# A change to a kernel

A Trainium2 kernel in raw Bass. Each change is traced through the code before it is run; then its result is given, and at the end why.

## The inputs

From the reference program:

~~~python
D_MODEL = 1024
BATCH = 1
SEQ = 1024
DEPTH = 2
DEC_BATCH = 8
DEC_SEQ = 1
PAST_LEN = 8192
PAGE_SIZE = 128
N_EVEN = (DEPTH + 1) // 2
N_ODD = DEPTH // 2
S5_WIDTH = D_MODEL // 2
S5_GROUP = 16
S5_GROUPS = S5_WIDTH // S5_GROUP
S5_STATE = 64
MLA_HEADS = 16
MLA_NOPE = 64
MLA_ROPE = 32
MLA_V = 64
MLA_Q_LORA = 384
MLA_KV_LORA = 256
MLA_THETA = 10000.0
MLA_SCALE = 1.0 / math.sqrt(MLA_NOPE + MLA_ROPE)
SWA_HEADS = 16
SWA_KV_HEADS = 4
SWA_HD = 64
SWA_GQ = SWA_HEADS // SWA_KV_HEADS
WINDOW = 128
ROT_DIM = SWA_HD // 4
ROPE_THETA = 500000.0
SWA_SCALE = 1.0 / math.sqrt(SWA_HD)
D_FF = 2816
CONV_W = 3
EPS = 1e-6
NEG = -1e30
Q_BLOCK = 128
EVEN_IN = S5_WIDTH + MLA_Q_LORA + MLA_KV_LORA + MLA_ROPE
EVEN_MIX = S5_WIDTH + MLA_HEADS * MLA_V
ODD_IN = (SWA_HEADS + 2 * SWA_KV_HEADS) * SWA_HD
ODD_MIX = SWA_HEADS * SWA_HD
kernel_name = 'hybrid_s5_mla_swa_convffn_step'
~~~

The reference program's inputs, by name, type and shape:

~~~text
x_prompt: float32 [1, 1024, 1024]
x_sample: float32 [8, 1, 1024]
page_table: int32 [8, 64]
state_s5_re: float32 [1, 8, 32, 64]
state_s5_im: float32 [1, 8, 32, 64]
cache_mla_ckv: float32 [1, 640, 128, 256]
cache_mla_krope: float32 [1, 640, 128, 32]
cache_swa_k: float32 [1, 8, 128, 4, 64]
cache_swa_v: float32 [1, 8, 128, 4, 64]
state_ffn_conv: float32 [2, 8, 2, 2816]
norm_mix: float32 [2, 1024]
norm_ffn: float32 [2, 1024]
final_norm: float32 [1024]
e_w_in: float32 [1, 1024, 1184]
e_s5_lam_re: float32 [1, 32, 64]
e_s5_lam_im: float32 [1, 32, 64]
e_s5_log_dt: float32 [1, 32]
e_s5_b_re: float32 [1, 32, 64, 16]
e_s5_b_im: float32 [1, 32, 64, 16]
e_s5_c_re: float32 [1, 32, 16, 64]
e_s5_c_im: float32 [1, 32, 16, 64]
e_s5_d: float32 [1, 512]
e_s5_w_glu: float32 [1, 512, 512]
e_s5_b_glu: float32 [1, 512]
e_q_norm: float32 [1, 384]
e_w_uq: float32 [1, 384, 16, 96]
e_kv_norm: float32 [1, 256]
e_w_uk: float32 [1, 256, 16, 64]
e_w_uv: float32 [1, 256, 16, 64]
e_w_out: float32 [1, 1536, 1024]
o_w_in: float32 [1, 1024, 1536]
o_sinks: float32 [1, 16]
o_w_out: float32 [1, 1024, 1024]
f_w_gate: float32 [2, 1024, 2816]
f_w_up: float32 [2, 1024, 2816]
f_conv_w: float32 [2, 3, 2816]
f_conv_b: float32 [2, 2816]
f_w_down: float32 [2, 2816, 1024]
~~~

## The kernel

This version passes the check below. Parts that the changes do not touch are left out, as marked.

~~~python
import math
from contextlib import ExitStack
import numpy as np
import concourse.bass as bass
from concourse import mybir
F32 = mybir.dt.float32
F32R = mybir.dt.float32r
I32 = mybir.dt.int32
ALU = mybir.AluOpType
ACT = mybir.ActivationFunctionType
AX = mybir.AxisListType.X
P = 128
D = 1024
KD = D // P
T = 1024
NS = 8
NT = T + NS
TT = NT // 3
# ... lines 19 to 47 left out
    def link(self, ins):
        self.mark(ins)
        self.settle()
# ... lines 51 to 56 left out
class Slabs:
    def __init__(self, nc, sb, sem, ones):
        self.nc, self.ones = nc, ones
        self.raw = sb("slab_raw", [P, 2, KD, P])
# ... lines 61 to 68 left out
        self.rows = 0
# ... lines 70 to 73 left out
    def load(self, sp, s, n, kc, src):
        sp.wait_ge(self.split_done[s], n + 1)
        sp.dma_start(self.raw[:, s, 0:kc, :], src).then_inc(self.raw_in[s], 16)
    def high(self, act, s, n, kc, rows):
        act.wait_ge(self.raw_in[s], (n + rows) * 16 + 16)
        act.wait_ge(self.mm_done[s], n + 1)
        self.nc.scalar.copy(self.hi[:, s, 0:kc, :], self.raw[:, s, 0:kc, :]).then_inc(self.hi_done[s], 1)
    def low(self, pool, s, n, kc):
        pool.wait_ge(self.hi_done[s], n + 1)
        self.nc.gpsimd.tensor_tensor(self.lo[:, s, 0:kc, :], self.raw[:, s, 0:kc, :],
                                     self.hi[:, s, 0:kc, :].bitcast(F32), ALU.subtract).then_inc(self.split_done[s], 1)
    def split(self, pool, s, n, kc):
        nc, raw = self.nc, self.raw[:, s, 0:kc, :]
        hi = self.hi[:, s, 0:kc, :]
        pool.wait_ge(self.raw_in[s], (n + self.rows) * 16 + 16)
        pool.wait_ge(self.mm_done[s], n + 1)
        one = self.ones[:, 0:1].unsqueeze(2).broadcast_to((P, kc, P))
        nc.gpsimd.tensor_tensor(hi, raw, one, ALU.mult).then_inc(self.hi_done[s], 1)
        pool.wait_ge(self.hi_done[s], n + 1)
        nc.gpsimd.tensor_tensor(self.lo[:, s, 0:kc, :], raw, hi.bitcast(F32),
                                ALU.subtract).then_inc(self.split_done[s], 1)
    def products(self, pe, s, n, kc, x_hi, x_lo, before=()):
# ... lines 96 to 98 left out
        for k in range(kc):
# ... lines 100 to 102 left out
            for t in range(3):
                cols = slice(t * TT, (t + 1) * TT)
                nc.tensor.matmul(out[:, t, 0:TT], a, x_hi(k)[:, cols], start=k == 0, stop=False)
                nc.tensor.matmul(out[:, t, 0:TT], b, x_hi(k)[:, cols], start=False, stop=False)
                last = nc.tensor.matmul(out[:, t, 0:TT], a, x_lo(k)[:, cols], start=False, stop=k == kc - 1)
        last.then_inc(self.mm_done[s], 1)
def build(nc, A, O):
    with ExitStack() as outer:
        def scope(ctx):
            def sb(name, shape, dt=F32):
                return ctx.enter_context(nc.sbuf_tensor("sb_" + name, shape, dt))
            def ps(name, shape, dt=F32):
                return ctx.enter_context(nc.psum_tensor("ps_" + name, shape, dt))
            return sb, ps
        def sem(name):
            return outer.enter_context(nc.semaphore(name))
        osb, _ = scope(outer)
        const_in = sem("const_in")
        ones = osb("ones", [P, P])
        slabs = Slabs(nc, osb, sem, ones)
# ... lines 123 to 130 left out
        def at(name, slot, shape, dt=F32, skip=0):
            return nc.alloc_sbuf_tensor_at("sb_" + name, shape, dt, offset=AT + slot * NT * 4 + skip)
# ... lines 133 to 136 left out
        V = nc.vector
# ... lines 138 to 140 left out
        with nc.Block() as block:
# ... lines 142 to 149 left out
            def _(dve):
                nc.vector.memset(ones[:, :], 1.0)
                nc.vector.memset(eps[:, :], EPS)
                for s in range(2):
                    dve.sem_inc(slabs.split_done[s], 1)
                    dve.sem_inc(slabs.mm_done[s], 1)
                    dve.sem_inc(slabs.free[s], 1)
# ... lines 157 to 168 left out
        def norm_dve(dve, i, m, x, gain, acc, sq):
            if gain is not None:
                dve.wait_ge(norm_hi, 8 * (i // 2) + m + 1)
                V.scalar_tensor_tensor(out=lo(m), in0=x, scalar=gain, in1=hi(m).bitcast(F32),
                                       op0=ALU.mult, op1=ALU.subtract).then_inc(norm_lo, 1)
# ... lines 174 to 178 left out
        def norm_sums(pe, i, acc, dst, t):
# ... lines 180 to 182 left out
            nc.tensor.matmul(dst(t), ones[:, :], acc[:, t * TT:(t + 1) * TT], start=True, stop=True).then_inc(norm_sum, 1)
# ... lines 184 to 218 left out
        with ExitStack() as ctx:
# ... lines 220 to 234 left out
            swap_lanes = [q ^ 16 for q in range(32)]
            thirds = [slice(t * TT, (t + 1) * TT) for t in range(3)]
            evacuated = lambda eng, q: eng.wait_ge(slabs.free[q % 2], n0 + q // 2 + 2)
            with nc.Block() as block:
# ... lines 239 to 263 left out
                def _(pe):
                    def lat_sums(i, a, *ts):
                        pe.wait_ge(lat_added, (2, 3)[i])
                        for t in ts:
                            if t == 2:
                                pe.wait_ge(lat_root, 3 * i + 1)
                            nc.tensor.matmul(tot(t), ones[:, :], a[:, thirds[t]], start=True, stop=True).then_inc(lat_sum, 1)
# ... lines 271 to 282 left out
                def _(act):
# ... lines 284 to 298 left out
                    nc.scalar.copy(v3(z[:, tile(0), :]), slabs.out[:, 0, :, 0:TT]).then_inc(slabs.free[0], 1)
# ... lines 300 to 314 left out
                def _(dve):
# ... lines 316 to 383 left out
                    dve.sem_inc(tab_done, 1)
# ... lines 385 to 390 left out
                    pr, pi = (lambda e: pw[:, 0, e, :]), (lambda e: pw[:, 1, e, :])
                    ar, ai = pr(1), pi(1)
# ... lines 393 to 396 left out
                    def power(e, a, b):
                        V.tensor_tensor(v1, pr(a), pr(b), ALU.mult)
                        V.tensor_tensor(v2, pi(a), pi(b), ALU.mult)
                        V.tensor_tensor(va, pr(a), pi(b), ALU.mult)
                        tt(am, pi(a), pr(b), ALU.mult)
                        tt(pr(e), v1, v2, ALU.subtract)
# ... lines 403 to 408 left out
                    ts(am, ar, 1.0, None, ALU.subtract)
                    tt(den, v1, v2, ALU.add)
                    ch.link(V.reciprocal(den, den))
                    for out, a, b, op in ((zr, am, ai, ALU.add), (zi, ai, am, ALU.subtract)):
# ... lines 413 to 422 left out
                    ch.link(V.stream_shuffle(kr_s[:, :], kr, swap_lanes))
# ... lines 424 to 430 left out
        outer.enter_context(mid)
        zsb, _ = scope(mid)
        mix5 = zsb("mix5", [P, 4, NT])
        mixa = zsb("mixa", [P, 8, NT])
        qs = zsb("mla_qs", [NOPE + ROPE, H, NS])
        sel = zsb("dec_sel", [P, H])
        wukT = z[0:NOPE, 0:4, :].rearrange("p a t -> p (a t)")[:, 0:H * KVL].rearrange("p (h c) -> p h c", h=H)
        wuv = slabs.raw.rearrange("p s k m -> p s (k m)")
        dec_w_in, pages_in = sem("dec_w_in"), sem("dec_pages_in")
# ... lines 440 to 447 stand in the diff
            for dst, src in ((wq, "w_uq"), (wkv, "w_ukv")):
                sp.dma_start(dst[:, :, :], A[src][bass.ds(gi, 1)].rearrange("a p k c -> p (a k) c")).then_inc(mla_in, 16)
        bg, glu_in = at("glu_b", 26, [P, 4], skip=3968), sem("glu_w_in")
        wg = slabs.raw.rearrange("p s k c -> p (s k c)").rearrange("p (m k c) -> p m k c", m=4, k=4)
        with ExitStack() as ctx:
            _, ps = scope(ctx)
# ... lines 454 to 462 left out
            last, sp_out = few("s5_last", [P, 2, NTILE5]), few("s5_pout", [P, 2, NTILE5])
# ... lines 464 to 466 left out
            tm = [slabs.raw.rearrange("p s k c -> p (s k c)"), g.rearrange("p r k c -> p (r k c)"),
# ... lines 468 to 475 left out
            rows4 = [slice(32 * k, 32 * k + 32) for k in range(4)]
            with nc.Block() as block:
# ... lines 478 to 488 left out
                def _(pe):
                    MM = nc.tensor.matmul
# ... lines 491 to 495 left out
                    for r in range(2):
                        for m in range(4):
                            for k in range(4):
                                mm = MM(bank[:, k, (r * 4 + m) * NS:(r * 4 + m + 1) * NS], bw[rows4[k], m, r, :],
                                        z[rows4[k], m, T:NT], start=True, stop=True)
                    mm.then_inc(bus_done, 1)
                    for l in range(1, LC):
                        b0 = (0, 6, 4, 6)[l]
# ... lines 504 to 508 left out
                        for r in range(2):
                            for m in range(4):
                                mm = nc.tensor.transpose(bank[:, b0 + r, m * P:(m + 1) * P],
# ... lines 512 to 529 left out
                    def local(q):
                        b0 = 4 + 2 * (q % 2)
# ... lines 532 to 542 left out
                    def carried(q):
                        b0 = 4 + 2 * (q % 2)
# ... lines 545 to 580 left out
                def _(act):
                    ch = Chain(act, act_chain, chain_at["act"])
                    act.wait_ge(bt_done, 1)
                    for r in range(2):
                        nc.scalar.copy(bpow[:, 0, r, :, :].rearrange("p a b -> p (a b)"), bank[:, 4 + r, :]).then_inc(bt_ev, 1)
                    for m in range(4):
                        nc.scalar.copy(u4[:, m, :, :], z[:, m, 0:T].rearrange("p (c j) -> p j c", j=LC)).then_inc(u_ready, 1)
                    for l in range(1, LC):
                        b0 = (0, 6, 4, 6)[l]
                        act.wait_ge(wst_done, l)
                        for r in range(2):
                            nc.scalar.copy(wst[:, l - 1, r, :, :].rearrange("p a b -> p (a b)"), bank[:, b0 + r, :]).then_inc(wst_ev, 1)
                    for q in range(4):
                        b0 = 4 + 2 * (q % 2)
# ... lines 595 to 603 left out
                def _(dve):
# ... lines 605 to 624 left out
                    pr, pi = (lambda e: pw[:, 0, e, :]), (lambda e: pw[:, 1, e, :])
# ... lines 626 to 639 left out
                    dve.sem_inc(bpow_done, 3)
# ... lines 641 to 649 left out
                    dve.sem_inc(cz_done, 1)
# ... lines 651 to 657 left out
                    V.tensor_tensor(ca[:, :, 1, :, :], ws(2, 4), ws(3, 4), ALU.subtract).then_inc(ca_done, 1)
# ... lines 659 to 669 left out
                    for q in range(4):
# ... lines 671 to 680 left out
                        first = ch.n
# ... lines 682 to 684 left out
                        upto(first)
# ... lines 686 to 688 left out
                        dve.sem_inc(s_read, 1)
                        ch.mark(V.tensor_tensor(w[2], w[2], w[3], ALU.subtract))
                        fourth = ch.n
                        for part, ready in ((0, third), (1, fourth)):
                            upto(ready)
                            for k in range(4):
                                m = V.tensor_tensor_scan(g[:, part, k, :], mag4[:, 4 * q + k:4 * q + k + 1].broadcast_to((P, NC5)),
# ... lines 696 to 706 left out
                        V.tensor_tensor(hh[:, q % 2, 0, :, 4:NC5 + 4], w[0], w[2], ALU.subtract)
                        upto(ch.n)
                        ch.link(V.tensor_tensor(hh[:, q % 2, 1, :, 4:NC5 + 4], w[1], w[3], ALU.add))
                        dve.sem_inc(h_done, 1)
                        V.tensor_copy(last[:, :, 4 * q:4 * q + 4], hh[:, q % 2, :, :, NC5 + 3])
# ... lines 712 to 714 left out
                    b8 = lambda v: v.unsqueeze(2).broadcast_to((P, NTILE5, NS))
                    for r, (zs, zo, a0, a1, op) in enumerate(((zr, zi, ar, ai, ALU.subtract), (zi, zr, ai, ar, ALU.add))):
# ... lines 717 to 724 left out
                    dve.sem_inc(hs_done, 1)
                    for r, (a0, a1, op) in enumerate(((zr, zi, ALU.subtract), (zi, zr, ALU.add))):
                        V.tensor_tensor(v1, last[:, 0, :], a0, ALU.mult)
                        tt(v2, last[:, 1, :], a1, ALU.mult)
                        tt(sp_out[:, r, :], v1, v2, op)
                    dve.sem_inc(fin_done, 1)
                    chain_at["dve"] = ch.n
        with ExitStack() as ctx:
            _, ps = scope(ctx)
            gate = at("glu_gate", 4, [P, 4, NT])
            out = ps("glu_out", [P, 2, 3, 512])
            mm_done, gate_done = sem("glu_mm_done"), sem("glu_gate_done")
            with nc.Block() as block:
                @block.sync
                def _(sp):
                    sp.dma_start(rot[:, :, :], A["rot_mla"]).then_inc(rot_in, 16)
                    fetch_heads(sp, 0)
                    sp.dma_start(mask[:, :, :], A["masks"]).then_inc(mask_in, 16)
                @block.tensor
                def _(pe):
# ... lines 745 to 751 stand in the diff
                                                           mix5[:, k, t * TT:(t + 1) * TT], start=k == 0, stop=k == 3)
# ... lines 753 to 758 stand in the diff
                        nc.scalar.activation(gate[:, m, :].rearrange("p (a b) -> p a b", a=3), out[:, m % 2, :, 0:TT],
# ... lines 760 to 774 stand in the diff
            rs, rinv, diag = sb("mla_rs", [P, 2, 4]), sb("mla_rinv", [P, 4]), sb("mla_diag", [P, 2, 2, P])
            over = sb("mla_over", [P, 1, P])
            bank = ps("mla_bank", [P, 8, 512])
            proj = sem("mla_proj")
            act_ev, dve_ev, qs_done = sem("mla_act_ev"), sem("mla_dve_ev"), sem("mla_qs_done")
            s_done, mx_done, exp_done = sem("mla_s"), sem("mla_mx"), sem("mla_exp")
# ... lines 781 to 786 stand in the diff
                qb = ((0, 7), (1, 6), (2, 5), (3, 4))[qd % 4][big]
                return qd, big, hh, qb, 2 * (qd // 4) + hh
            def batches(u):
                qd, big, hh, qb, _ = unit(u)
                b = 6 * qd + 3 * hh + big
                return [(b + j, 4 * j, min(4, qb + 1 - 4 * j)) for j in range(1 + big)]
            def score(u):
                _, big, hh, qb, _ = unit(u)
                s = bank[:, 2 * hh:2 * hh + 2, :].rearrange("p a b -> p (a b)") if big else bank[:, 4, :]
                return s[:, 0:(qb + 1) * P]
            last_of = lambda pr: 4 * (pr // 2) + 2 + pr % 2
            split3 = lambda ap: ap.rearrange("p (a b) -> p a b", a=3)
            split2 = lambda ap: ap.rearrange("p (a b) -> p a b", a=2)
            with nc.Block() as block:
                @block.sync
                def _(sp):
# ... lines 803 to 838 stand in the diff
                        queries(0, 3)
                        pe.wait_ge(act_ev, gi * 5 + 1)
                        queries(1, 0)
                        pe.wait_ge(o_done, gi * NPAIR + 1)
                        keys(0, 6)
                        pe.wait_ge(act_ev, gi * 5 + 2)
                        keys(1, 3)
                        for v, b0 in enumerate((5, 6, 7, 0)):
                            if v == 1:
                                pe.wait_ge(dve_ev, gi * 5 + 3)
# ... lines 849 to 856 stand in the diff
                            if big and u >= 4:
                                pe.wait_ge(exp_done, gi * UNITS + (u - 2))
                            elif not big and u >= 2:
                                pe.wait_ge(exp_done, gi * UNITS + u)
                            for c0 in range(0, (qb + 1) * P, 512):
                                c1 = min((qb + 1) * P, c0 + 512)
                                m = MM(score(u)[:, c0:c1], qg[:, h, qb * P:(qb + 1) * P], kg[:, h, c0:c1], start=True, stop=True)
                            m.then_inc(s_done, 1)
                        def turn(u):
                            qd, big, hh, qb, h = unit(u)
                            pe.wait_ge(exp_done, gi * UNITS + (u + 2))
                            for b, b0, nb in batches(u):
                                if b >= 2:
                                    pe.wait_ge(t_ev, gi * NB + b)
                                for q in range(nb):
                                    m = nc.tensor.transpose(bank[:, 5 + b % 2, q * P:(q + 1) * P],
                                                            prob[big][:, hh, (b0 + q) * P:(b0 + q + 1) * P], ident[:, :])
                                m.then_inc(t_done, 1)
                        def values(pr):
                            u = last_of(pr)
                            qd, big, _, qb, h = unit(u)
                            pe.wait_ge(t_ev, gi * NB + (batches(u)[-1][0] + 2))
                            pe.wait_ge(o_done, gi * NPAIR + (pr + 1))
                            for kb in range(qb + 1):
                                for hh in range(2):
# ... lines 882 to 888 stand in the diff
                            m.then_inc(pv_done, 1)
                        pe.wait_ge(act_ev, gi * 5 + 3)
                        scores(0)
                        pe.wait_ge(act_ev, gi * 5 + 5)
                        scores(1)
                        pe.wait_ge(dve_ev, gi * 5 + 5)
                        for u in range(UNITS + 1):
                            if u + 2 < UNITS:
                                scores(u + 2)
                            if u < UNITS:
                                turn(u)
                            if u >= 3 and u % 4 in (3, 0):
                                values((u - 3) // 4 * 2 + (u % 4 == 0))
                @block.scalar
                def _(act):
                    act.sem_inc(exp_done, 1)
# ... lines 905 to 911 stand in the diff
                        m.then_inc(act_ev, 1)
                        act.wait_ge(proj, gi * NPROJ + 5)
                        for hh in range(2):
                            m = nc.scalar.copy(split2(kg[0:NOPE, 2 + hh, :]), bank[hh * NOPE:(hh + 1) * NOPE, 3:5, :])
                        m.then_inc(act_ev, 1)
                        for v, b0 in ((1, 6), (3, 0)):
                            act.wait_ge(proj, gi * NPROJ + (6 + v))
                            nc.scalar.copy(vg[:, 2 * v:2 * v + 2, :], split2(bank[:, b0, :])).then_inc(act_ev, 1)
# ... lines 920 to 927 left out
                        def turned(u):
                            qd, big, hh, qb, _ = unit(u)
                            if qd >= 2:
                                act.wait_ge(pv_done, gi * NPAIR + (2 * (qd - 2) + big + 1))
                            for b, b0, nb in batches(u):
                                act.wait_ge(t_done, gi * NB + (b + 1))
                                nc.scalar.copy(probT[big][:, qd % 2, hh, b0:b0 + nb, :],
# ... lines 935 to 941 left out
                def _(dve):
                    ch = Chain(dve, dve_chain, chain_at["dve"])
                    dve.sem_inc(o_done, 1)
                    V.tensor_copy(kg[NOPE:QK, :, :], z[0:ROPE, 9, 0:T].unsqueeze(1).broadcast_to((ROPE, HG, T)))
                    dve.wait_ge(mask_in, 16)
                    dve.wait_ge(rot_in, 16)
                    n0 = ch.n
                    PER = 2 + 2 * UNITS + NPAIR
# ... lines 950 to 957 stand in the diff
                            m = V.tensor_tensor(qg[NOPE:QK, h, :], ra[r0, :], rb[r0, :], ALU.add)
                        m.then_inc(dve_ev, 1)
                        dve.wait_ge(proj, gi * NPROJ + 3)
                        for hh in range(2):
                            m = V.tensor_copy(split3(qg[0:NOPE, 2 + hh, :]), bank[hh * NOPE:(hh + 1) * NOPE, 0:3, 0:TT])
                        m.then_inc(dve_ev, 1)
                        dve.wait_ge(proj, gi * NPROJ + 4)
# ... lines 965 to 967 left out
                        for v, b0 in ((0, 5), (2, 7)):
                            dve.wait_ge(proj, gi * NPROJ + (6 + v))
                            V.tensor_copy(vg[:, 2 * v:2 * v + 2, :], split2(bank[:, b0, :])).then_inc(dve_ev, 1)
                        def maximum(u):
                            qd, big, hh, qb, _ = unit(u)
                            s, c = score(u), slice(u % 4, u % 4 + 1)
# ... lines 974 to 978 left out
                        def inverse(pr):
                            big = pr % 2
                            dve.wait_ge(exp_done, gi * UNITS + (last_of(pr) + 2))
                            V.reciprocal(rinv[:, 2 * big:2 * big + 2],
                                         rs[:, pr // 2 % 2, 2 * big:2 * big + 2]).then_inc(rinv_done, 1)
                        def outputs(pr):
                            qd, big, _, qb, _ = unit(last_of(pr))
                            dve.wait_ge(pv_done, gi * NPAIR + (pr + 1))
# ... lines 987 to 990 left out
                        dve.wait_ge(act_ev, gi * 5 + 2)
# ... lines 992 to 1003 left out
        rotary.close()
# ... lines 1005 to 1008 left out
        with ExitStack() as ctx:
# ... lines 1010 to 1029 left out
            pv_done, o_ev, own_done, own_ev = sem("dec_pv"), sem("dec_o_ev"), sem("dec_own"), sem("dec_own_ev")
# ... lines 1031 to 1039 left out
            def fetch_sp(sp, w):
                if w >= CKS:
                    sp.wait_ge(pv_done, w - CKS + 1)
                for g in range(4):
                    fetch(sp, mybir.EngineType.SP, w, g, sp_pages)
            def fetch_act(act, w):
                if w >= CKS:
                    act.wait_ge(pv_done, w - CKS + 1)
                for g in range(4):
                    fetch(act, mybir.EngineType.Activation, w, g, act_pages)
            with nc.Block() as block:
# ... lines 1051 to 1057 left out
                def _(pe):
                    MM = nc.tensor.matmul
# ... lines 1060 to 1085 left out
                    def scores(w, half):
                        if w % NU == 0 and half == 0:
                            pe.wait_ge(q_ready, w // NU + 1)
                        pe.wait_ge(turned, 2 * w + half + 1)
# ... lines 1090 to 1098 left out
                    def values(w):
# ... lines 1100 to 1110 left out
                        m.then_inc(pv_done, 1)
# ... lines 1112 to 1159 left out
                def _(dve):
# ... lines 1161 to 1179 left out
                    dve.sem_inc(dve_i, 1)
# ... lines 1181 to 1207 left out
                    def outputs(w):
                        n, k = w // NU, slice(w % 2, w % 2 + 1)
                        dve.wait_ge(pv_done, w + 1)
# ... lines 1211 to 1224 left out
                    dve.sem_inc(dve_i, 1)
# ... lines 1226 to 1242 left out
                    dve.sem_inc(dve_i, 1)
# ... lines 1244 to 1249 left out
                    dve.sem_inc(dve_i, 1)
# ... lines 1251 to 1257 left out
        HK, HT, QT = KD // 2, NT // 2, NT // 4
# ... lines 1259 to 1281 left out
        a_hi, a_lo = g_parts[3]
# ... lines 1283 to 1293 left out
        def one(f):
# ... lines 1295 to 1315 left out
        def x_act(act, layer, m, gain, n_ffn, highs=()):
# ... lines 1317 to 1330 left out
            nc.scalar.copy(T2(k, 0), T2f(k)).then_inc(x_hi_done, 1)
            nc.scalar.mul(B22(k, 0), x[:, m, HALF[1]], g_m).then_inc(x_hi_done, 1)
            nc.scalar.copy(T3(k, 0), T3f(k)).then_inc(x_hi_done, 1)
            act.wait_ge(x_f32, XF * layer + HK + 3 * k + 3)
            nc.scalar.copy(T4(k, 0), T4f(k)).then_inc(x_hi_done, 1)
        def x_dve(dve, layer, m, gain):
# ... lines 1337 to 1339 left out
            def low(piece, k, src, n, scalar=None):
                dve.wait_ge(x_hi_done, n_h + n)
                hi_f = piece(k, 0).bitcast(F32)
                if scalar is None:
                    V.tensor_tensor(piece(k, 1), src, hi_f, ALU.subtract).then_inc(x_lo_done, 1)
                else:
                    V.scalar_tensor_tensor(out=piece(k, 1), in0=src, scalar=scalar, in1=hi_f, op0=ALU.mult,
                                           op1=ALU.subtract).then_inc(x_lo_done, 1)
            first, second = halves(m)
            if m < HK:
                V.tensor_tensor(T1f(m), first, second, ALU.subtract).then_inc(x_f32, 1)
# ... lines 1351 to 1357 left out
            V.scalar_tensor_tensor(out=t3, in0=second, scalar=g_m, in1=t3, op0=ALU.mult, op1=ALU.subtract).then_inc(x_f32, 1)
# ... lines 1359 to 1362 left out
            V.scalar_tensor_tensor(out=t4, in0=first, scalar=g_m, in1=t2, op0=ALU.mult, op1=ALU.subtract).then_inc(x_f32, 1)
# ... lines 1364 to 1366 left out
        def x_dve_last(dve, layer):
            for k in range(HK):
                t4 = T4f(k)
                dve.wait_ge(x_hi_done, XH * layer + 2 * HK + 6 * k + 6)
                V.tensor_tensor(T4(k, 1), t4, T4(k, 0).bitcast(F32), ALU.subtract).then_inc(x_lo_done, 1)
        def w_sum(dve, at_pair, q):
# ... lines 1373 to 1376 left out
            elif q == 1:
                dve.wait_ge(slabs.raw_in[0], n(16, 16 * W_BEFORE[at_pair.layer] + 16))
                dve.wait_ge(ffn_sum, n(4, 1))
                V.tensor_tensor(wt2[:, :, :], wt[:, :, :], w_gate[0], ALU.subtract).then_inc(ffn_sum, 1)
            elif q == 2:
                dve.wait_ge(ffn_lo, n(7, 2))
                dve.wait_ge(ffn_sum, n(4, 2))
                V.tensor_tensor(wt[:, :, :], wt2[:, :, :], w_gate[1], ALU.subtract).then_inc(ffn_sum, 1)
            else:
                V.tensor_tensor(w_up[0], w_gate[0], w_up[0], ALU.subtract).then_inc(ffn_sum, 1)
        def w_high(act, at_pair, q):
# ... lines 1388 to 1398 left out
            nc.scalar.copy(w_slot(slabs.hi, q), W_FROM[q]).then_inc(ffn_hi, 1)
        def ffn_sp(sp, layer, n):
# ... lines 1401 to 1403 left out
            rows = lambda f, s: A["f_w_gu"][layer, one(f), s].rearrange("a p k m -> p (a k) m")
            def keep(p):
                sp.wait_ge(ffn_a, p.n(1, 1))
                sp.dma_start(a_dram[layer, one(p.f())].rearrange("a p t -> p (a t)"), c[:, :]).then_inc(ffn_out, 16)
            for s in range(2):
                sp.wait_ge(slabs.split_done[s], n + 1)
                sp.dma_start(slabs.raw[:, s, :, :], rows(0, s)).then_inc(slabs.raw_in[s], 16)
            def next_rows(p):
                for s in range(2):
                    sp.wait_ge(ffn_lo, p.n(7, 6 + s))
                    sp.dma_start(slabs.raw[:, s, :, :], rows(p.f(1), s)).then_inc(slabs.raw_in[s], 16)
# ... lines 1415 to 1440 left out
        def ffn_pool(pool, layer, n):
            slabs.rows += KF
            with pool.Fori(0, KF) as ci:
                p = Pair(layer, 0, ci)
                for q in range(7):
                    pool.wait_ge(ffn_hi, p.n(7, q + 1))
                    nc.gpsimd.tensor_tensor(w_slot(slabs.lo, q), W_FROM[q], w_slot(slabs.hi, q).bitcast(F32),
                                            ALU.subtract).then_inc(ffn_lo, 1)
# ... lines 1449 to 1464 left out
        def ffn_sums(pe, i):
            pe.wait_ge(norm_added, 7 * i + 7)
            for t in range(3):
                nc.tensor.matmul(ffn_sum_at(t), ones[:, :], acc[:, t * TT:(t + 1) * TT], start=True, stop=True).then_inc(norm_sum, 1)
        def ffn_roots(act, i):
            norm_roots(act, i, ffn_sum_at, D)
        def ffn_pe(pe, layer, n, i, last_pair=None):
            bA, bB, bC, bD = ffn_banks()
            bank_of = (bA, bC, bB, bA, bD, bA, bC)
            def product(p, q, paced=False):
                pe.wait_ge(ffn_lo, p.n(7, q + 1))
                whi, wlo = w_slot(slabs.hi, q), w_slot(slabs.lo, q)
                for k in range(HK):
                    if paced:
                        pe.wait_ge(x_lo_done, x_lo_count(layer, q, k))
                    for h in range(2):
                        cols = slice(h * QT, (h + 1) * QT)
# ... lines 1482 to 1535 left out
        def a_high(act, layer, grp, ks):
            for k in ks:
                act.wait_ge(ffn_scaled, layer * KF + FIRST[grp] + k + 1)
                nc.scalar.copy(g_parts[grp][0][:, k, :], g_f32[grp][:, k, :]).then_inc(ffn_ahi, 1)
# ... lines 1540 to 1544 left out
        def a_low(dve, layer, grp, k):
            dve.wait_ge(ffn_ahi, layer * KF + FIRST[grp] + k + 1)
            a_h, a_l = (t[:, k, :] for t in g_parts[grp])
            V.tensor_tensor(a_l, g_f32[grp][:, k, :], a_h.bitcast(F32), ALU.subtract).then_inc(ffn_alo, 1)
        def ffn_act(act, layer, n, i):
            bA, bB, bC, bD = ffn_banks()
            def pair(p, kind, held=()):
                nxt = Pair(layer, p.f0 + 1, p.ci)
                last = kind == "last"
                tap = lambda q: taps[:, one(p.f()), q:q + 1].rearrange("p a b -> p (a b)")
                act.wait_ge(ffn_mm, p.n(7, 1))
                nc.scalar.copy(two(s1), bA).then_inc(ffn_copied, 1)
# ... lines 1557 to 1608 left out
        def ffn_dve(dve, ch, layer, n, i, x, last, count=KD):
            bA, bB, bC, bD = ffn_banks()
            CH = 5
            def pair(p, kind, held=()):
# ... lines 1613 to 1617 left out
                def up_sums():
# ... lines 1619 to 1622 left out
                    V.tensor_tensor(two(vb), two(s1), bC, ALU.subtract).then_inc(ffn_left, 1)
# ... lines 1624 to 1656 left out
                if kind == "first":
# ... lines 1658 to 1664 left out
                    V.tensor_tensor(two(g_half[1]), two(vb), bD, ALU.subtract).then_inc(ffn_left, 1)
# ... lines 1666 to 1768 left out
        def out_parts(act, src, p, passes, n):
# ... lines 1770 to 1772 left out
            for k in range(4):
                nc.scalar.copy(m_parts(p, passes)[0][:, k, :], src(k)).then_inc(part_hi, 1)
        def out_rests(dve, src, p, passes, p0):
            for k in range(4):
                dve.wait_ge(part_hi, p0 + 4 * p + k + 1)
                m_hi, m_lo = m_parts(p, passes)
                V.tensor_tensor(m_lo[:, k, :], src(k), m_hi[:, k, :].bitcast(F32),
                                ALU.subtract).then_inc(part_lo, 1)
# ... lines 1781 to 1827 left out
        with ExitStack() as ctx:
# ... lines 1829 to 1835 left out
            with nc.Block() as block:
# ... lines 1837 to 1879 left out
                def _(act):
# ... lines 1881 to 1889 left out
                    for v in range(4):
                        act.wait_ge(vt_done, v + 1)
                        nc.scalar.copy(vn[:, 2 * v:2 * v + 2, :].rearrange("p a b -> p (a b)"), extra[:, v % 2, :]).then_inc(vt_ev, 1)
                @block.vector
                def _(dve):
# ... lines 1895 to 1909 left out
                    for q in range(12):
# ... lines 1911 to 1914 left out
                        dve.sem_inc(slabs.free[q % 2], 1)
# ... lines 1916 to 1923 left out
        with ExitStack() as ctx:
# ... lines 1925 to 1947 left out
            pv_done, o_ev = sem("swa_pv_done"), sem("swa_o_ev")
# ... lines 1949 to 1955 left out
            with nc.Block() as block:
                @block.sync
                def _(sp):
# ... lines 1959 to 1970 left out
                    with sp.Fori(0, 3) as i:
                        for s in range(2):
                            sp.wait_ge(pv_done, i * UN + (4 * s + 6))
# ... lines 1974 to 1978 left out
                def _(pe):
                    MM = nc.tensor.matmul
                    pe.sem_inc(t_done, 4)
                    pe.sem_inc(pv_done, 2)
                    pe.wait_ge(mask_done, 1)
                    def scores(i, j):
                        s, p, half = units[j]
# ... lines 1986 to 2006 left out
                    def values(i, j):
                        s, p, half = units[j]
# ... lines 2009 to 2016 left out
                        m.then_inc(pv_done, 1)
# ... lines 2018 to 2034 left out
                def _(act):
                    act.sem_inc(exp_done, 2)
                    act.sem_inc(ta_ev, 1)
                    act.sem_inc(o_ev, 2)
# ... lines 2039 to 2046 left out
                    def turned(i, j):
                        act.wait_ge(t_done, i * 2 * UN + (2 * j + 5))
                        act.wait_ge(pv_done, i * UN + (j + 1))
                        nc.scalar.copy(probT[:, j % 2, 0, :], bank[:, 4, :]).then_inc(ta_ev, 1)
                    def outputs(i, j):
                        s, p, half = units[j]
                        c0 = 4 * p + 2 * half
                        act.wait_ge(pv_done, i * UN + (j + 3))
# ... lines 2055 to 2071 left out
                def _(dve):
                    V = nc.vector
                    ch = Chain(dve, dve_chain, chain_at["dve"])
                    dve.sem_inc(td_ev, 1)
# ... lines 2076 to 2081 left out
                    def maximum(i, j):
                        s, p, half = units[j]
# ... lines 2084 to 2092 left out
                        V.tensor_tensor(heads(dsm), sink, heads(m4), ALU.subtract).then_inc(mx_done, 1)
# ... lines 2094 to 2101 left out
                    def turned(i, j):
                        dve.wait_ge(t_done, i * 2 * UN + (2 * j + 6))
                        dve.wait_ge(pv_done, i * UN + (j + 1))
# ... lines 2105 to 2135 left out
            with nc.Block() as block:
# ... lines 2137 to 2140 left out
                def _(pe):
                    MM = nc.tensor.matmul
# ... lines 2143 to 2158 left out
                    MM(bank[:, 3, 0:P], ones[:, :], dg[:, :], start=True, stop=True).then_inc(pe1, 1)
                    pe.wait_ge(ac1, 1)
                    MM(bank[:, 4, 0:P], ones[:, :], s_sb[:, :], start=True, stop=True).then_inc(pe1, 1)
# ... lines 2162 to 2178 left out
                def _(dve):
# ... lines 2180 to 2206 left out
                    V.tensor_tensor(nh(es1[:, :]), sink, nh(m_all[:, :]), ALU.subtract).then_inc(dv1, 1)
# ... lines 2208 to 2225 left out
        with ExitStack() as ctx:
# ... lines 2227 to 2268 left out
            def spread(pe, t):
                pe.wait_ge(end_dg, t + 1)
                nc.tensor.matmul(end_scale(t), ones[0:TQ, :], rstd[0:TQ, thirds[t]], start=True, stop=True).then_inc(end_spread, 1)
# ... lines 2272 to 2366 left out
def _rotary(width, rows, theta, positions, rotated=None):
    half = width // 2
# ... lines 2369 to 2458 left out
    return tuple(c(a) for a in (
        y[:T][None], y[T:][:, None], s5p[0], s5p[1], ckv[:T][None, None], kr[:T][None, None],
        k[:P].reshape(1, 1, P, KVH, HD), v[:P].reshape(1, 1, P, KVH, HD), pc,
        s5s[0], s5s[1], ckv[T:].reshape(1, NS, 1, KVL), kr[T:].reshape(1, NS, 1, ROPE),
        k[P:].reshape(1, NS, 1, KVH, HD), v[P:].reshape(1, NS, 1, KVH, HD), sc))
~~~

## The check

Each version is built for the chip and then run in the instruction-level simulator with its race detector on. The run must end, and the outputs must be finite and agree with the reference within bounds. A version can fail by a data race, a semaphore race, a deadlock, NaN or inf, wrong values, a read of memory that it has not written, or a refusal by the build. The simulator fills memory that was never written with NaN and refuses most reads of bytes that still belong to an earlier tile.

## Change 1, to the kernel above

~~~diff
--- before.py
+++ after.py
@@ -440,8 +440,16 @@
         rotary = ExitStack()
         outer.enter_context(rotary)
         rot = rotary.enter_context(nc.sbuf_tensor("sb_rot_mla", [P, 2, NT], F32))
+        W_AT = nc.sbuf_base
         wq, wkv = (rotary.enter_context(nc.sbuf_tensor("sb_mla_" + n, s, F32)) for n, s in
                    (("wq", [P, 3, 3 * P]), ("wkv", [P, 2, 4 * P])))
+        wq_lo = nc.alloc_sbuf_tensor_at("sb_mla_wq_lo", [P, 3, 3 * P], F32R, offset=W_AT)
+        wkv_lo = nc.alloc_sbuf_tensor_at("sb_mla_wkv_lo", [P, 2, 4 * P], F32R, offset=W_AT + 9 * P * 4)
+        wq_hi, wkv_hi = (rotary.enter_context(nc.sbuf_tensor("sb_mla_" + n, s, F32R)) for n, s in
+                         (("wq_hi", [P, 3, 3 * P]), ("wkv_hi", [P, 2, 4 * P])))
+        lat_lo = at("lat_lo", -6, [P, 5, NT], F32R)
+        lat_hi = [at(f"lat_hi{c}", slot, [P, NT], F32R) for c, slot in enumerate((-8, -7, -11, 10, 11))]
+        LAT_COLS = (NT, NT, NT, T, T)
         mask = rotary.enter_context(nc.sbuf_tensor("sb_mla_mask", [P, 2, P], F32))
         mla_in, mask_in, rot_in = sem("mla_w_in"), sem("mask_in"), sem("rot_in")
         def fetch_heads(sp, gi):
@@ -745,7 +753,7 @@
                     pe.wait_ge(glu_in, 32)
                     for m in range(4):
                         if m >= 2:
-                            pe.wait_ge(gate_done, m - 1)
+                            pe.wait_ge(gate_done, 7 + m - 1)
                         for t in range(3):
                             for k in range(4):
                                 last_mm = nc.tensor.matmul(out[:, m % 2, t, 0:TT], wg[:, m, k, :],
@@ -753,6 +761,12 @@
                         last_mm.then_inc(mm_done, 1)
                 @block.scalar
                 def _(act):
+                    for c in range(5):
+                        cols = slice(0, LAT_COLS[c])
+                        nc.scalar.copy(lat_hi[c][:, cols], z[:, 4 + c, cols]).then_inc(gate_done, 1)
+                    act.wait_ge(mla_in, 32)
+                    nc.scalar.copy(wq_hi[:, :, :], wq[:, :, :]).then_inc(gate_done, 1)
+                    nc.scalar.copy(wkv_hi[:, :, :], wkv[:, :, :]).then_inc(gate_done, 1)
                     act.wait_ge(glu_in, 32)
                     for m in range(4):
                         act.wait_ge(mm_done, m + 1)
@@ -760,15 +774,22 @@
                                              ACT.Sigmoid, bias=bg[:, m:m + 1]).then_inc(gate_done, 1)
                 @block.vector
                 def _(dve):
+                    for c in range(5):
+                        cols = slice(0, LAT_COLS[c])
+                        dve.wait_ge(gate_done, c + 1)
+                        V.tensor_tensor(lat_lo[:, c, cols], z[:, 4 + c, cols], lat_hi[c][:, cols].bitcast(F32), ALU.subtract)
+                    for q, (lo_w, w, hi_w) in enumerate(((wq_lo, wq, wq_hi), (wkv_lo, wkv, wkv_hi))):
+                        dve.wait_ge(gate_done, 6 + q)
+                        V.tensor_tensor(lo_w[:, :, :], w[:, :, :], hi_w[:, :, :].bitcast(F32), ALU.subtract)
                     dve.wait_ge(mm_done, 4)
                     for m in range(4):
-                        dve.wait_ge(gate_done, m + 1)
+                        dve.wait_ge(gate_done, 7 + m + 1)
                         nc.vector.tensor_tensor(mix5[:, m, :], mix5[:, m, :], gate[:, m, :], ALU.mult)
         HG, QK = 4, NOPE + ROPE
         with ExitStack() as ctx:
             sb, ps = scope(ctx)
             qg, kg, vg = sb("mla_q", [QK, HG, NT]), sb("mla_k", [QK, HG, T]), sb("mla_v", [P, QB, HG * DV])
-            qraw, ra, rb = sb("mla_qraw", [P, NT]), z[:, 0, :], z[:, 1, :]
+            qraw, ra, rb = slabs.raw.rearrange("p s k m -> p (s k m)")[:, 0:NT], z[:, 0, :], z[:, 1, :]
             prob = [sb("mla_prob_s", [P, 2, 512]), sb("mla_prob_l", [P, 2, T])]
             probT = [sb("mla_probT_s", [P, 2, 2, 4, P]), sb("mla_probT_l", [P, 2, 2, QB, P])]
             mx, nmx = sb("mla_mx", [P, 4]), sb("mla_nmx", [P, 4])
@@ -781,6 +802,8 @@
             t_done, t_ev, rinv_done, diag_done = sem("mla_t"), sem("mla_t_ev"), sem("mla_rinv"), sem("mla_diag")
             pv_done, o_done = sem("mla_pv"), sem("mla_o")
             UNITS, NPROJ, NB, NPAIR = 32, 9, 48, 16
+            SPLIT_AT, DIAGS = 8, NPAIR + 4
+            DIAG0 = DIAGS + 1 - SPLIT_AT - 4
             swap_lanes = [q ^ 16 for q in range(32)]
             def unit(u):
                 qd, big, hh = u // 4, u % 2, u // 2 % 2
@@ -803,36 +826,62 @@
                     with sp.Fori(0, 3) as gi:
                         sp.wait_ge(proj, gi * NPROJ + NPROJ)
                         fetch_heads(sp, gi + 1)
+                    sp.wait_ge(proj, 4 * NPROJ)
                     sp.wait_ge(dve_ev, 4 * 5)
                     sp.dma_start(wukT[:, :, :], A["w_ukT"]).then_inc(dec_w_in, 16)
                     sp.dma_start(wuv[:, :, :], A["w_uv"]).then_inc(dec_w_in, 16)
                     sp.dma_start(sel[:, :], A["sel"]).then_inc(dec_w_in, 16)
                 @block.gpsimd
                 def _(pool):
-                    with pool.Fori(0, 4) as gi:
-                        for pr in range(NPAIR):
+                    def next_weights(gi):
+                        pool.wait_ge(mla_in, gi * 32 + 64)
+                        for hi_w, w in ((wq_hi, wq), (wkv_hi, wkv)):
+                            one = ones[:, 0:1].unsqueeze(2).broadcast_to(tuple(w.shape))
+                            nc.gpsimd.tensor_tensor(hi_w[:, :, :], w[:, :, :], one, ALU.mult).then_inc(diag_done, 1)
+                        pool.wait_ge(diag_done, gi * DIAGS + (DIAG0 + SPLIT_AT + 2))
+                        for lo_w, w, hi_w in ((wq_lo, wq, wq_hi), (wkv_lo, wkv, wkv_hi)):
+                            nc.gpsimd.tensor_tensor(lo_w[:, :, :], w[:, :, :], hi_w[:, :, :].bitcast(F32),
+                                                    ALU.subtract).then_inc(diag_done, 1)
+                    def diagonals(gi, prs):
+                        for pr in prs:
                             big = pr % 2
                             pool.wait_ge(rinv_done, gi * NPAIR + (pr + 1))
                             nc.gpsimd.tensor_tensor(diag[:, big], ident[:, :].unsqueeze(1).broadcast_to((P, 2, P)),
                                                     rinv[:, 2 * big:2 * big + 2].unsqueeze(2).broadcast_to((P, 2, P)),
                                                     ALU.mult).then_inc(diag_done, 1)
+                    pool.sem_inc(diag_done, DIAG0)
+                    with pool.Fori(0, 3) as gi:
+                        diagonals(gi, range(SPLIT_AT))
+                        next_weights(gi)
+                        diagonals(gi, range(SPLIT_AT, NPAIR))
+                    diagonals(3, range(SPLIT_AT))
+                    pool.sem_inc(diag_done, 4)
+                    diagonals(3, range(SPLIT_AT, NPAIR))
                 @block.tensor
                 def _(pe):
                     MM = nc.tensor.matmul
                     with pe.Fori(0, 4) as gi:
+                        def in_parts(out, a, b, first, last):
+                            (a_hi, a_lo), (b_hi, b_lo) = a, b
+                            MM(out, a_hi, b_hi, start=first, stop=False)
+                            MM(out, a_lo, b_hi, start=False, stop=False)
+                            return MM(out, a_hi, b_lo, start=False, stop=last)
+                        latent = lambda c, cols: (lat_hi[c][:, cols], lat_lo[:, c, cols])
                         def queries(tile, b0):
+                            rows = slice(tile * P, (tile + 1) * P)
                             for t in range(3):
                                 for k in range(3):
-                                    m = MM(bank[:, b0 + t, 0:TT], wq[:, k, tile * P:(tile + 1) * P],
-                                           z[:, 4 + k, t * TT:(t + 1) * TT], start=k == 0, stop=k == 2)
+                                    m = in_parts(bank[:, b0 + t, 0:TT], (wq_hi[:, k, rows], wq_lo[:, k, rows]),
+                                                 latent(k, slice(t * TT, (t + 1) * TT)), k == 0, k == 2)
                             m.then_inc(proj, 1)
                         def keys(tile, b0):
+                            rows = slice(tile * P, (tile + 1) * P)
                             for t in range(2):
                                 for k in range(2):
-                                    m = MM(bank[:, b0 + t, :], wkv[:, k, tile * P:(tile + 1) * P],
-                                           z[:, 7 + k, t * 512:(t + 1) * 512], start=k == 0, stop=k == 1)
+                                    m = in_parts(bank[:, b0 + t, :], (wkv_hi[:, k, rows], wkv_lo[:, k, rows]),
+                                                 latent(3 + k, slice(t * 512, (t + 1) * 512)), k == 0, k == 1)
                             m.then_inc(proj, 1)
-                        pe.wait_ge(mla_in, gi * 32 + 32)
+                        pe.wait_ge(diag_done, gi * DIAGS + 1)
                         pe.wait_ge(exp_done, gi * UNITS + 1)
                         queries(2, 0)
                         pe.wait_ge(t_ev, gi * NB + 1)
@@ -849,8 +898,8 @@
                             for half in range(2):
                                 tok = slice((2 * v + half) * P, (2 * v + half + 1) * P)
                                 for k in range(2):
-                                    m = MM(bank[:, b0, half * 256:half * 256 + 256], z[:, 7 + k, tok],
-                                           wkv[:, k, 2 * P:4 * P], start=k == 0, stop=k == 1)
+                                    m = in_parts(bank[:, b0, half * 256:half * 256 + 256], latent(3 + k, tok),
+                                                 (wkv_hi[:, k, 2 * P:4 * P], wkv_lo[:, k, 2 * P:4 * P]), k == 0, k == 1)
                             m.then_inc(proj, 1)
                         def scores(u):
                             qd, big, hh, qb, h = unit(u)
@@ -882,7 +931,7 @@
                                     MM(bank[hh * DV:(hh + 1) * DV, 7, big * 256:big * 256 + P],
                                        vg[:, kb, (h - 1 + hh) * DV:(h + hh) * DV], probT[big][:, qd % 2, hh, kb, :],
                                        start=kb == 0, stop=kb == qb)
-                            pe.wait_ge(diag_done, gi * NPAIR + (pr + 1))
+                            pe.wait_ge(diag_done, gi * DIAGS + (DIAG0 + pr + 1 + (4 if pr >= SPLIT_AT else 0)))
                             for hh in range(2):
                                 m = MM(bank[hh * DV:(hh + 1) * DV, 7, big * 256 + P:big * 256 + 2 * P], ones[:, 0:DV],
                                        diag[:, big, hh, :], start=True, stop=True)
@@ -905,7 +954,7 @@
                     act.sem_inc(t_ev, 1)
                     with act.Fori(0, 4) as gi:
                         act.wait_ge(proj, gi * NPROJ + 1)
-                        nc.scalar.copy(split3(qraw[:, :]), bank[:, 0:3, 0:TT]).then_inc(act_ev, 1)
+                        nc.scalar.copy(split3(qraw), bank[:, 0:3, 0:TT]).then_inc(act_ev, 1)
                         act.wait_ge(proj, gi * NPROJ + 2)
                         for hh in range(2):
                             m = nc.scalar.copy(split3(qg[0:NOPE, hh, :]), bank[hh * NOPE:(hh + 1) * NOPE, 3:6, 0:TT])
@@ -950,8 +999,8 @@
                     with dve.Fori(0, 4) as gi:
                         ch.n, ch.local = n0 + gi * PER, 0
                         dve.wait_ge(act_ev, gi * 5 + 1)
-                        V.tensor_tensor(ra, qraw[:, :], rot[:, 0, :], ALU.mult)
-                        ch.link(V.stream_shuffle(rb, qraw[:, :], swap_lanes))
+                        V.tensor_tensor(ra, qraw, rot[:, 0, :], ALU.mult)
+                        ch.link(V.stream_shuffle(rb, qraw, swap_lanes))
                         ch.link(V.tensor_tensor(rb, rb, rot[:, 1, :], ALU.mult))
                         for h in range(HG):
                             r0 = slice(32 * h, 32 * h + 32)
~~~

### Trace

1. Hunks in order.
- Allocation: `wq_lo` and `wkv_lo` (F32R) are placed at `W_AT` and `W_AT + 9*P*4`; `wq_hi`, `wkv_hi` are new; `lat_lo` sits at slot -6 (5 slots wide); `lat_hi` at slots -8, -7, -11, 10, 11.
- GLU PE: the `gate_done` wait is shifted by 7.
- GLU ACT: five copies into `lat_hi`, a wait on `mla_in` 32, two copies into `wq_hi`/`wkv_hi`, all incrementing `gate_done`.
- GLU DVE: five subtracts into `lat_lo`, two into `wq_lo`/`wkv_lo`; gate wait shifted by 7.
- `qraw` becomes a view of `slabs.raw`.
- Constants: `SPLIT_AT` 8, `DIAGS` 20, `DIAG0` 9.
- SP gains `wait_ge(proj, 4 * NPROJ)`.
- Pool: `next_weights`, `diagonals`, loop cut to 3 trips plus a tail.
- PE: projections become three float32r matmuls; the `mla_in` wait becomes a `diag_done` wait.
- Values projection in parts; `diag_done` wait renumbered.
- ACT and DVE use the new `qraw`.

2. Aliasing of the low weights. `wq` is 3·384·4 = 4608 bytes = 9·128·4, so `wq_lo` covers `wq` and `wkv_lo` covers `wkv` exactly, if `nc.sbuf_base` is the next free address. The subtract is an exact in-place elementwise operation, `lo = w - hi`. After it the bytes hold the low part, and PE no longer names `wq` or `wkv`. The next write under the name `wq` is the DMA of `fetch_heads`, traced in step 5.

3. `gate_done` in the GLU block. ACT alone increments it: 1 to 5 for `lat_hi`, 6 and 7 for the weights, 8 to 11 for the sigmoids. The Trainium skill, page "PSUM — Partial Sum Buffer", states that the ScalarE queue is strict FIFO and that an engine-attached increment fires on completion. PE at m=2 needs `7 + 1` = 8, the sigmoid of m=0 that frees bank slot 0; m=3 needs 9. DVE needs c+1 = 1..5, then 6, 7, then 8..11. Every number names the right producer. Is there a cycle? ACT needs `mla_in` 32, given by the two DMAs of `fetch_heads(sp, 0)`, issued without a wait. PE m=0,1 need only `glu_in`. No cycle forms.

4. `diag_done` counts. The start value is 9. Trip 0: diagonals give 10..17, the high parts 18, 19, the wait is `0 + 9 + 8 + 2` = 19, the low parts give 20, 21, diagonals 8..15 give 22..29. Trip 1 starts at 29 = 9 + 20. PE at the head of trip gi waits `gi*20 + 1`: 1, 21, 41, 61, and 21 is the last low part of pool trip 0. For gi=0 the weights come from the earlier block. `values(pr)` waits `9 + pr + 1` = 10..17, then `9 + pr + 5` = 22..29 for pr 8..15. Trip 3: base 69, diagonals 70..77, `sem_inc` 4 gives 81, diagonals 82..89, and PE waits 60 + 22 = 82 up to 89. The numbers agree.

5. Weight buffers across trips. SP refills `wq`/`wkv` after `proj >= gi*9 + 9`; trip gi gives queries 3, keys 2, values 4 = 9 increments, all completions of matmuls, so every read of the low parts is done. Pool waits `mla_in >= gi*32 + 64`, both DMAs complete, which also orders the overwrite of `wq_hi` after PE's reads. The next refill follows PE's trip gi+1, which follows `diag_done` 21. This chain closes the RAW and WAR pairs. The value 9 that PE sees at gi=0 comes from one increment of 9, and only one source can meet the wait for 1.

6. The added `pool.sem_inc(diag_done, 4)` in the tail. Its neighbour in front is the `tensor_tensor` writing `diag[:, 1]` for pr=7, with `then_inc(diag_done, 1)`. No wait stands between them. The page cited in step 3 states that semaphore operations run on the sequencer, which waits only for earlier instructions to be dispatched, not completed. So the +4 can fire while diagonal 7 is in flight: the value goes from 76 to 80. PE's `values(7)` in trip 3 waits `60 + 9 + 7 + 1` = 77. That wait is met either by diagonal 7's completion (76→77) or by the +4 (76→80), and in the second case the `ones × diag` matmul reads `diag[:, 1]` before it is written. Does anything else order it? `values(7)` waits `t_ev` and `o_done`, neither tied to the pool's diagonal 7. In trips 0 to 2 the four increments belong to engine instructions issued after the diagonal, so they are not sequencer operations; only the tail breaks the pattern. Is diagonal 6 also exposed? At 75 with 6 and 7 both in flight, +4 gives 79, which meets 76 as well. The passing code's `dve.sem_inc(h_done, 1)` follows `ch.link`, which settles first; the pool tail has no such settle. The wait for 77 can therefore be met by two unordered increments.

7. `qraw` on `slabs.raw`. The flat row is 2·8·128 = 2048 elements, and 1032 fits. `wg` is the same memory, read by PE in the GLU block, which ends before the MLA block. `wuv` overwrites it after `dve_ev >= 20`; the DVE reads of `qraw` are linked before the first `dve_ev` of trip 3, and ACT's write precedes them through `act_ev`. That refill is ordered. ACT's write in trip gi+1 follows `proj`, which follows PE's `dve_ev >= gi*5 + 5`.

8. Placement of `lat_hi`, `lat_lo`. `gate` occupies slots 4..7, `bg` slot 26, `lat_lo` -6..-2, so these three do not collide. The value of `AT` and the placement of `z` are left out. `LAT_COLS` writes T columns for c=3,4; keys and values read columns below 1024 only, queries read NT columns of c=0..2. Every read is covered by a write. `wukT` lies in `z[:, 0:4]` and the new `proj >= 36` wait only delays it.

9. PSUM groups. `start=first` falls on the first matmul of k=0 only. In the values loop the second half's start clears bank bits after the first half's group has ended, leaving data intact. Float32r outputs from ACT, DVE and GpSimd have the same form as `Slabs.high`, `low` and `split`, SBUF operands throughout. The dropped lo·lo term is small. SBUF grows by 8704 bytes less 4128 for `qraw`; the total cannot be formed.

10. Weighing. Counts, refills and aliases close in steps 3 to 5 and 7. The fault that stands is step 6: an unordered sequencer increment on `diag_done` that can meet PE's wait for 77 in the last trip. It is first visible at that wait, before the read of `diag` it fails to guard, so a semaphore race is expected, with a data race on `diag` as the second reading. The unseen slot placement of step 8 leaves a smaller chance of an earlier failure.

Verdict before the run: it fails with a semaphore race (chance of passing: 30 in 100).

### Result

The version failed with a semaphore race.

~~~text
SemaphoreRace: Pool (I-2296) increments semaphore 179:mla_diag from 77 to 81 and is not ordered after PE (I-2858)'s wait for it >= 76, which can be met by Pool (I-2293) (incremented it to 76) and also by this update: on hardware the wait may pass after either.
~~~

## Trying a fix

Step 6 found this fault: the tail's `pool.sem_inc(diag_done, 4)`, Pool I-2296 from 77 to 81, can meet PE's wait for 76 that I-2293, diagonal 6, counts. A Pool wait for 3 * 20 + 9 + 8 = 77 must precede it.

~~~diff
--- before.py
+++ after.py
@@ -856,4 +856,5 @@
                         diagonals(gi, range(SPLIT_AT, NPAIR))
                     diagonals(3, range(SPLIT_AT))
+                    pool.wait_ge(diag_done, 3 * DIAGS + DIAG0 + SPLIT_AT)
                     pool.sem_inc(diag_done, 4)
                     diagonals(3, range(SPLIT_AT, NPAIR))
~~~

The wait for 77 places the increment of 4 after the completions of diagonals 6 and 7, so neither PE's wait for 76 nor its wait for 77 can be met early. Counts stay 81, then 82 to 89. No cycle forms, because diagonals 0 to 7 do not depend on the padding. The remaining risk is a second fault hidden behind this one, such as a slot overlap or lost precision, which weighs less than the closed order. Chance of passing: 82 in 100.

The patched version passed the check.

The run confirms that the wait for 3 · 20 + 9 + 8 = 77 closes the order on `diag_done` and that no second fault showed; the patched version was not run on a chip. The patch cures the fault and keeps all of the change. It gives up no overlap of diagonals in the tail: Pool only holds back the `sem_inc` of 4 until diagonal 7 has completed. Slot placement and precision passed in the simulator.

## Why change 1 failed

For a wait for at least a count, an increment that it did not count is safe when ordered after the wait or after the increments counted. The tail's +4 had neither order. Before the change, each count on `diag_done` rode on a diagonal's completion.

The Trainium skill, page "PSUM — Partial Sum Buffer", says the sequencer waits for dispatch only. A chip is exposed too (not run): the matmul of `values(7)` can read pair 5's `diag[:, 1]`.

The trace in hindsight. Step 6 decided it: it found the unordered `pool.sem_inc(diag_done, 4)` and noted that 76 was exposed too. Step 10 is right that the +4 can meet the wait for 77, but false in "It is first visible at that wait": the first wait reported is the one for 76, in `values(6)`, one pair earlier. The counts of steps 3 to 5 recount correctly. Step 2 left open whether `nc.sbuf_base` is the next free address, step 8 rested on the left-out placement of `AT` and `z`, and step 9 could not form the space total. The patched version keeps those lines unchanged and passed, which settles these doubts for the build and the simulator.

To carry over. When a bare `sem_inc` pads a count that instruction-attached increments otherwise carry, as in this peeled last trip, list every lower wait on that semaphore that the jump could meet, and check that a wait or an explicit drain places the `sem_inc` after the increments those waits count, or that a wait places it after the consumer has passed them.
